# A change to a kernel

A Trainium2 kernel in raw Bass. Each change is traced through the code before it is run; then its result is given, and at the end why.

## The inputs

From the reference program:

~~~python
D_MODEL = 1024
BATCH = 1
SEQ = 256
DEPTH = 1
GRID_W = 64
NA_HEADS = 8
NA_HEAD_DIM = 64
NA_ROWS = 8
NA_COLS = 16
SWA_Q_HEADS = 8
SWA_KV_HEADS = 2
SWA_HEAD_DIM = 64
SWA_WINDOW = 128
SWA_BLOCK = 128
ROPE_THETA = 10000.0
N_EXPERTS = 32
TOP_K = 4
D_FF_EXPERT = 1024
SWIGLU_LIMIT = 7.0
SWIGLU_ALPHA = 1.702
EXPERT_BLOCK = 256
RMS_EPS = 1e-5
NA_WIDTH = NA_HEADS * NA_HEAD_DIM
SWA_Q_WIDTH = SWA_Q_HEADS * SWA_HEAD_DIM
SWA_KV_WIDTH = SWA_KV_HEADS * SWA_HEAD_DIM
IN_SIZES = (NA_WIDTH, NA_WIDTH, NA_WIDTH, SWA_Q_WIDTH, SWA_KV_WIDTH, SWA_KV_WIDTH, D_MODEL, D_MODEL)
D_IN = sum(IN_SIZES)
IN_SPLITS = tuple(int(v) for v in np.cumsum(IN_SIZES)[:-1])
kernel_name = 'hybrid_natten_swa_moe_encoder'
_drawn_inputs = setup_inputs
def setup_inputs(seed: int = 0) -> dict:
    key = jax.random.key(seed)
    ks = jax.random.split(key, 18)
    f32 = jnp.float32
    def nrm(k, shape, scale):
        return jax.random.normal(k, shape, f32) * scale
    return {
        'x': nrm(ks[0], (BATCH, SEQ, D_MODEL), 1.0),
        'norm1_g': 1.0 + nrm(ks[1], (DEPTH, D_MODEL), 0.02),
        'w_in': nrm(ks[2], (DEPTH, D_MODEL, D_IN), D_MODEL ** -0.5),
        'b_in': nrm(ks[3], (DEPTH, D_IN), 0.02),
        'na_rpb': nrm(ks[4], (DEPTH, NA_HEADS, 2 * NA_ROWS - 1, 2 * NA_COLS - 1), 0.5),
        'swa_sinks': nrm(ks[5], (DEPTH, SWA_Q_HEADS), 1.0),
        'w_up_a': nrm(ks[6], (DEPTH, NA_WIDTH, D_MODEL), NA_WIDTH ** -0.5),
        'w_up_b': nrm(ks[7], (DEPTH, SWA_Q_WIDTH, D_MODEL), SWA_Q_WIDTH ** -0.5),
        'w_out': nrm(ks[8], (DEPTH, D_MODEL, D_MODEL), D_MODEL ** -0.5),
        'norm2_g': 1.0 + nrm(ks[9], (DEPTH, D_MODEL), 0.02),
        'w_router': nrm(ks[10], (DEPTH, D_MODEL, N_EXPERTS), D_MODEL ** -0.5),
        'b_router': nrm(ks[11], (DEPTH, N_EXPERTS), 0.01),
        'w1': nrm(ks[12], (DEPTH, N_EXPERTS, D_MODEL, 2 * D_FF_EXPERT), D_MODEL ** -0.5),
        'b1': nrm(ks[13], (DEPTH, N_EXPERTS, 2 * D_FF_EXPERT), 0.02),
        'w2': nrm(ks[14], (DEPTH, N_EXPERTS, D_FF_EXPERT, D_MODEL), D_FF_EXPERT ** -0.5),
        'b2': nrm(ks[15], (DEPTH, N_EXPERTS, D_MODEL), 0.02),
        'final_g': 1.0 + nrm(ks[16], (D_MODEL,), 0.02),
    }
def setup_inputs(seed=0):
    import zlib
    import numpy as np
    out = dict(_drawn_inputs(seed))
    spreads = {}
    factors = {'swa_sinks': 64.0,
     'b1': 14.988,
     'b2': 17.365,
     'final_g': 23.39,
     'norm1_g': 3.84,
     'norm2_g': 4.646,
     'b_router': 5.13}
    for name, (base, spread) in spreads.items():
        noise = np.random.default_rng([zlib.crc32(name.encode()), seed]).standard_normal(out[name].shape)
        drawn = base * np.exp(spread * noise) if base else spread * noise
        out[name] = __import__('jax').numpy.asarray(drawn.astype(out[name].dtype))
    for name, factor in factors.items():
        out[name] = (out[name] * factor).astype(out[name].dtype)
    return out
~~~

## The kernel

This version passes the check below. Parts that the changes do not touch are left out, as marked.

~~~python
from contextlib import ExitStack
import numpy as np
import concourse.bass as bass
from concourse import mybir
F32 = mybir.dt.float32
BF16 = mybir.dt.bfloat16
I32 = mybir.dt.int32
ALU = mybir.AluOpType
ACT = mybir.ActivationFunctionType
AX = mybir.AxisListType
P = 128
D = 1024
T = 256
MT = T // P
KD = D // P
GRID_W, ROWS, NA_ROWS, NA_COLS = 64, 4, 8, 16
HEADS, DH = 8, 64
NA_W = HEADS * DH
KV_HEADS = 2
WINDOW = 128
THETA = 10000.0
E, TOPK, FF = 32, 4, 1024
LIMIT, ALPHA, EPS = 7.0, 1.702, 1e-5
D_IN = 3 * NA_W + NA_W + 2 * KV_HEADS * DH + 2 * D
SCALE = DH ** -0.5
CW = 256
SLOT_F = 2048
# ... lines 28 to 36 left out
CAP = 64
PARTS = 3
OVER = 16
OVER_MAX = T * TOPK // (CAP + 1)
NBC = E + OVER
# ... lines 42 to 51 left out
CONST = {}
# ... lines 53 to 57 left out
def shape_constants():
# ... lines 59 to 62 left out
    inv = (THETA ** (-np.arange(half, dtype=np.float32) / half)).astype(np.float32)
# ... lines 64 to 67 left out
    first = np.clip(col - NA_COLS // 2, 0, GRID_W - NA_COLS)[:, None]
# ... lines 69 to 81 left out
class Chain:
    def __init__(self, eng, sem):
        self.eng, self.sem, self.base, self.n = eng, sem, 0, 0
    def link(self, ins):
        ins.then_inc(self.sem, 1)
        self.n += 1
        self.eng.wait_ge(self.sem, self.base + self.n)
def build_block(nc, consts, vec_in, xT_in, norm1_g, w_in, b_in, na_rpb, swa_sinks, w_up_a, w_up_b, w_out,
                norm2_g, w_router, b_router, w1, b1, w2, b2, final_g, out):
    with ExitStack() as ctx:
        def sb(name, shape, dt=F32):
            return ctx.enter_context(nc.sbuf_tensor(name, shape, dt))
        def sem(name):
            return ctx.enter_context(nc.semaphore(name))
        ring = sb("ring", [P, 2 * PAIRS, SLOT_F])
        cst = sb("cst", [P, KEPT_W])
        x2n = sb("x2n", [P, MT, D])
        work = sb("work", [P, 3200])
        pairs = ring[:].rearrange("p (s two) n -> p s (two n)", two=2)
# ... lines 101 to 117 left out
        gate_s, sig_s, xgT = (cut(512 * n, 512) for n in range(3))
# ... lines 119 to 124 left out
        pick = cut(3072, 128).rearrange("p (m s) -> p m s", m=MT)
# ... lines 126 to 152 left out
        vec = sb("vec", [P, n_vec])
# ... lines 154 to 159 left out
        ssq = sb("ssq", [P, 3, MT])
        msq = sb("msq", [P, 3, MT])
        rstd = sb("rstd", [P, 3, MT])
        mx = sb("mx", [P, 2, 2])
        neg_mx = sb("neg_mx", [P, 2, 2])
        den = sb("den", [P, 2, 2])
        e_sink = sb("e_sink", [P, 2, 2])
        logT = cut(2816, T)
        logit = sb("logit", [P, MT, E + 4])
        left_over = sb("left_over", [P, MT, E + 4])
# ... lines 170 to 175 stand in the diff
        place = sb("place", [P, MT, NBC])
        share = sb("share", [P, MT, NBC])
        is_exp = sb("is_exp", [PARTS * E, NBC])
        shareT, placeT = gate_s[:, 0:T], sig_s[0:E, 0:T]
        extra = sb("extra", [E, 4])
        from_j = sb("from_j", [E, OVER])
        sel_off = sb("sel_off", [E, OVER])
        over = sb("over", [E, OVER])
        ctrl = sb("ctrl", [1, OVER + 1], I32)
        b1_pick = sb("b1_pick", [PARTS * E, CAP], BF16)
        bank = ctx.enter_context(nc.psum_tensor("bank", [P, 8, 512], F32))
        quarter = lambda b: bank[:, b, :].rearrange("p (a t) -> p a t", t=P)
        half_ = lambda b: bank[:, b, :].rearrange("p (a t) -> p a t", t=T)
        rank_done, consts_16 = sem("rank_done"), sem("consts_16")
# ... lines 190 to 195 left out
        kept_consts_landed = sem("kept_consts_landed")
# ... lines 197 to 201 left out
        half_used = sem("half_used")
        landed = [sem(f"chunk_landed{n}") for n in range(SLOTS + 1)]
        pair_landed = [[sem(f"pair_landed{par}_{c}") for c in range(W1_CH + W2_CH)] for par in range(2)]
        chunk_used = sem("chunk_used")
# ... lines 206 to 219 left out
        x2T_ready, x2_sq_ready, x2_summed = sem("x2T_ready"), sem("x2_sq_ready"), sem("x2_summed")
        x2_turned, x2n_ready, wr_ready, x2_ssq_done = sem("x2_turned"), sem("x2n_ready"), sem("wr_ready"), sem("x2_ssq_done")
        logT_done, logT_ready, log_done = sem("logT_done"), sem("logT_ready"), sem("log_done")
        top_ready, top_exp, chosen_ready, count_done = sem("top_ready"), sem("top_exp"), sem("chosen_ready"), sem("count_done")
# ... lines 224 to 229 stand in the diff
        scatT_done, scatT_ready, down_ready, scatter_done = sem("scatT_done"), sem("scatT_ready"), sem("down_ready"), sem("scatter_done")
        piece_landed = [sem(f"last_piece_landed{n}") for n in range(8)]
        z_done, square_act, act_out = sem("z_done"), sem("square_act"), sem("act_out")
        y_done, out_ready, out_stored = sem("y_done"), sem("out_ready"), sem("out_stored")
        def C(name):
            at = CONST[name]
            if at.start < KEPT_W:
                return cst[:, at]
            return attn_cst[:, at.start - KEPT_W:at.stop - KEPT_W]
        def slot_of(chunk):
            return (chunk - 1) % SLOTS if chunk else SLOTS
        def landings(chunk):
# ... lines 242 to 247 left out
        def pair_of(par, c):
            return c if par else BLK + c
        BLK = W1_CH + W2_CH
        LISTED = 9
# ... lines 252 to 260 left out
        BS, BT, BO, BK = 3, 5, 7, 3
        BF, BQ, BR = 4, 6, 7
        UPB = [4, 2, 0, 6]
        OUTB = [2, 3, 0]
# ... lines 265 to 270 stand in the diff
            w = ring[:, slot_of(c), :].rearrange("p (k n) -> p k n", n=CW)
            return w[:, 4 * kh:4 * kh + 4, a * P:(a + 1) * P]
        def h_block(kh, m):
# ... lines 274 to 279 stand in the diff
        @block.sync
        def _(sp):
            for n, ks in enumerate(FIRST):
                cols = slice(ks.start * CW, ks.stop * CW)
                sp.dma_start(xT[:, ks, :], xT_in[:, ks, :]).then_inc(xT_landed[n], 16)
# ... lines 285 to 293 left out
            def load_chunk(blk, c, par, used):
                sp.wait_ge(chunk_used, used)
                sp.dma_start(pairs[:, pair_of(par, c), :], pair_source(blk, c)).then_inc(pair_landed[par][c], 16)
            def pair_source(e, c, cols=slice(0, PAIR_F)):
                w, at = (w1, c) if c < W1_CH else (w2, c - W1_CH)
                return w[bass.ds(e, 1), :, at, cols].rearrange("e p n -> p (e n)")
            def load_half(blk, c, par, part, landed):
                cols = slice(part * SLOT_F, (part + 1) * SLOT_F)
                sp.dma_start(pairs[:, pair_of(par, c), cols], pair_source(blk, c, cols)).then_inc(landed, 16)
            for n in range(1, PRE):
                if n == SLOTS + 1:
                    load_chunk(0, 0, 0, 1)
                if n > SLOTS:
                    sp.wait_ge(chunk_used, n - SLOTS + 1)
                sp.dma_start(ring[:, slot_of(n), :], chunk_source(n)).then_inc(landed[slot_of(n)], 16)
                if n == 2:
                    sp.dma_start(attn_cst, consts[:, KEPT_W:]).then_inc(consts_landed, 16)
                    sp.dma_start(cst[:, P:], consts[:, P:KEPT_W]).then_inc(kept_consts_landed, 16)
# ... lines 312 to 333 left out
            sp.wait_ge(chunk_used, outp + 3)
            load_half(1, 5, 1, 0, half_landed[0])
            sp.wait_ge(chunk_used, PRE)
            load_half(1, 5, 1, 1, pair_landed[1][5])
            load_half(0, 5, 0, 0, pair_landed[0][5])
            for c in range(BLK):
# ... lines 340 to 342 left out
                sp.wait_ge(half_used, SPLIT.index(c) + 1)
                load_half(2, c, 0, 0, half_landed[2 + SPLIT.index(c)])
                sp.wait_ge(chunk_used, PRE + c + 1)
# ... lines 346 to 354 left out
            for c in range(BLK):
                if c == W1_CH:
                    sp.wait_ge(chunk_used, (E - 4) * BLK + PRE + BLK)
# ... lines 358 to 362 left out
                sp.wait_ge(chunk_used, (E - 3) * BLK + PRE + c + 1)
                for n, cols in LAST_CUTS[c]:
                    sp.dma_start(pairs[:, pair_of(1, c), cols], pair_source(E - 1, c, cols)).then_inc(piece_landed[n], 16)
            sp.wait_ge(chunk_used, PRE + (E - 1) * BLK + 1)
# ... lines 367 to 377 left out
            for m in range(MT):
                sp.wait_ge(out_ready, m + 1)
                sp.dma_start(out[0, m * P:(m + 1) * P, 0:512], x2n[:, m, 0:512]).then_inc(out_stored, 16)
            sp.wait_ge(out_stored, 2 * 16 * MT)
        @block.gpsimd
        def _(pool):
# ... lines 384 to 386 left out
            def power(n, tiles, count):
                pool.wait_ge(msq_ready, count)
                pool.tensor_tensor(rstd[:, n, tiles], msq[:, n, tiles], minus_half[:, tiles], ALU.pow).then_inc(rstd_ready, 1)
# ... lines 390 to 392 left out
            for hd in range(HEADS):
                v = na_bias[:, hd, :].rearrange("p (a c) -> p a c", c=GRID_W)
                mask = C("na_mask").rearrange("p (o c) -> p o c", o=1).to_broadcast([P, DR, GRID_W])
                pool.tensor_tensor(v, v, mask, ALU.add).then_inc(masked_bias, 1)
            pool.wait_ge(kept_consts_landed, 16)
            pool.tensor_copy(before_16[:], C("before")).then_inc(consts_16, 1)
            pool.memset(ones_16[:], 1.0).then_inc(consts_16, 1)
            def weight_sums(c):
                n, s = c - SEVEN_C, w_sums[:, c % 2]
                pool.wait_ge(landed[slot_of(c)], landings(c))
                if n >= 2:
                    pool.wait_ge(chunk_used, c - 1)
                pool.tensor_tensor(s[:, 0], w_block(c, 0, 0), w_block(c, 0, 1), ALU.subtract).then_inc(w_sum_ready, 1)
                pool.wait_ge(w_sum_ready, 4 * n + 1)
                pool.tensor_tensor(w_block(c, 0, 1), w_block(c, 0, 1), w_block(c, 1, 1), ALU.add).then_inc(w_sum_ready, 1)
# ... lines 408 to 418 left out
        def _(pe):
            def project_first():
# ... lines 421 to 429 left out
                last.then_inc(chunk_used, 1)
            def sum_squares():
                pe.wait_ge(ones_set, 1)
                pe.wait_ge(sq_sum_ready, 1)
                for m in range(MT):
                    last = pe.matmul(bank[:, BQ, m:m + 1], sq_sum[:, m * P:(m + 1) * P], ones[:, 0:1], start=True, stop=True)
                last.then_inc(ssq_done, 1)
# ... lines 437 to 445 left out
            def gate_products(c, part):
# ... lines 447 to 455 left out
                if part == 0:
                    pe.wait_ge(landed[slot_of(c)], landings(c))
# ... lines 458 to 466 left out
                else:
# ... lines 468 to 470 left out
                    product(dst[:, 2, :], s[:, 2], h_block(1, 1)).then_inc(chunk_used, 1)
            def project(c, turned):
# ... lines 473 to 475 left out
                pe.wait_ge(landed[slot_of(c)], landings(c))
# ... lines 477 to 500 left out
                last.then_inc(chunk_used, 1)
# ... lines 502 to 557 left out
            for n in range(N_UP):
# ... lines 559 to 568 left out
                pe.wait_ge(landed[slot_of(c)], landings(c))
# ... lines 570 to 573 left out
                last.then_inc(chunk_used, 1)
            def out_block(b, ks):
                c = N_IN + N_UP + b // 2
                w = ring[:, slot_of(c), :].rearrange("p (k n) -> p k n", n=CW)
                if ks[0] == 0:
                    pe.wait_ge(landed[slot_of(c)], landings(c))
                    if b >= 3:
                        pe.wait_ge(x2T_ready, b - 2)
                for k in ks:
                    if b < 3 and k in (0, 4):
                        pe.wait_ge(merged_ready, 2 if b == 2 else k // 4 + 1)
                    last = pe.matmul(half_(OUTB[b % 3])[:, 0, :], w[:, k, b % 2 * P:(b % 2 + 1) * P], merged[:, k, :],
                                     start=k == 0, stop=k == KD - 1)
                if ks[-1] == KD - 1:
                    last.then_inc(chunk_used if b % 2 else out_block_done, 1)
            def turn_x2(b):
                pe.wait_ge(x2T_ready, b + 1)
                for m in range(MT):
                    last = pe.matmul(bank[:, BY + 2 * m + b // 4, b % 4 * P:(b % 4 + 1) * P], xT[:, b, m * P:(m + 1) * P],
                                     C("ident"), start=b % 4 == 0, stop=False, skip_group_check=True)
                if b % 4 == 3:
                    last.then_inc(x2_turned, 1)
            def router_product(half):
                pe.wait_ge(wr_ready, 1)
                pe.wait_ge(x2T_ready, 4 * half + 4)
                for g in range(4):
                    last = pe.matmul(bank[E * g:E * (g + 1), LOG, 0:T], wr[:, 4 * half + g, :], xT[:, 4 * half + g, :],
                                     start=half == 0, stop=half == 1)
                if half:
                    last.then_inc(logT_done, 1)
            first, second = list(range(0, 4)), list(range(4, KD))
            out_block(0, first)
# ... lines 606 to 617 stand in the diff
                    last = pe.matmul(bank[:, SSQ, m:m + 1], sq_tile(b)[:, m * P:(m + 1) * P], ones[:, 0:1],
# ... lines 619 to 627 stand in the diff
            pe.wait_ge(logT_ready, 1)
            for m in range(MT):
                last = pe.matmul(bank[:, LOGN, m * E:(m + 1) * E], logT[:, m * P:(m + 1) * P], C("fold"),
                                 start=True, stop=True)
            last.then_inc(log_done, 1)
            for b in range(KD - 3, KD):
                turn_x2(b)
            parts = [(BG, 0), (BG, 1), (BU, 0), (BU, 1)]
            def add_b1(b, first=False):
                pe.wait_ge(b1_pick_ready, b + 1)
                if not first:
                    pe.wait_ge(scatT_ready, b + 1)
                for q, (bk, a) in enumerate(parts):
                    pe.matmul(bank[CAP * a:CAP * (a + 1), bk, :], b1_pick[:], b1_parts[:, q * 512:(q + 1) * 512],
                              start=True, stop=False)
            pe.wait_ge(b1_split, 1)
            pe.wait_ge(msq_ready, 2)
            add_b1(0, first=True)
            pe.wait_ge(chosen_ready, 1)
            pe.wait_ge(consts_16, 2)
            pe.matmul(bank[:, RANK, 0:E], before_16[:], chosen[:, 0, :], start=True, stop=True)
            pe.matmul(bank[:, RANK, E:2 * E], ones_16[:], chosen[:, 0, :], start=True, stop=False)
# ... lines 650 to 656 stand in the diff
                for m in tiles:
                    for a in range(2):
                        last = pe.matmul(bank[CAP * a:CAP * (a + 1), BX, :], pick[:, m, :],
                                         x2n[:, m, a * 512:(a + 1) * 512], start=m == 0, stop=m == 1)
                if MT - 1 in tiles:
                    last.then_inc(xg_done, 1)
            def turn(dst, src, n, done):
                for j in range(n):
                    last = pe.transpose(quarter(dst)[:, j, :], src(j), C("ident"))
                last.then_inc(done, 1)
            turn_gathered = lambda: turn(BX, lambda j: xg[:, j * P:(j + 1) * P], 4, xgT_done)
            def add_b2():
                pe.wait_ge(b2_landed, 16)
                for m in range(MT):
                    for a in range(2):
                        pe.matmul(bank[:, BY + 2 * m + a, :], shareT[b2_rows, m * P:(m + 1) * P],
                                  b2_sb[:, a * 512:(a + 1) * 512], start=False, stop=False, skip_group_check=True)
            def list_blocks(step):
                if step == 0:
                    pe.wait_ge(extra_ready, 1)
                    pe.wait_ge(down_ready, LISTED)
                    pe.matmul(bank[0:E, BH, 0:1], C("before")[0:E, 0:E], extra[:, 0:1],
                              start=True, stop=True).then_inc(start_done, 1)
                if step == 1:
                    pe.wait_ge(tr_ready, 1)
                    for m in range(MT):
                        pe.transpose(bank[:, BH, m * P:(m + 1) * P], share_rep[:, m].rearrange("p r e -> p (r e)"), C("ident"))
                        last = pe.transpose(bank[0:E, BH, (2 + m) * P:(3 + m) * P], place[:, m, 0:E], C("ident"))
                    last.then_inc(tr_done, 1)
                if step == 2:
                    pe.wait_ge(tr_ready, 2)
                    for m in range(MT):
                        tok = slice(m * P, (m + 1) * P)
                        pe.matmul(bank[:, BH, m * OVER:(m + 1) * OVER], placeT[:, tok], over[:], start=True, stop=False)
                        pe.matmul(bank[:, BH, m * OVER:(m + 1) * OVER], ones[0:E, :], sel_off[:], start=False, stop=True)
                        pe.matmul(bank[:, BH, (2 + m) * OVER:(3 + m) * OVER], shareT[0:E, tok], over[:], start=True, stop=True)
                    pe.matmul(bank[0:PARTS * E, BH, 6 * OVER:7 * OVER], C("groups")[0:E, :], over[:], start=True, stop=True)
                    pe.matmul(bank[0:1, BH, 4 * OVER:5 * OVER], C("expert")[0:E, :], over[:], start=True, stop=True)
                    pe.matmul(bank[0:1, BH, 5 * OVER:5 * OVER + 1], extra[:, 0:1], ones[0:E, 0:1],
                              start=True, stop=True).then_inc(list_done, 1)
            def scatter(closes=False):
                for m in range(MT):
                    for a in range(2):
                        rows = slice(CAP * a, CAP * (a + 1))
                        last = pe.matmul(bank[:, BY + 2 * m + a, :], scatT[rows, m * P:(m + 1) * P], down_s[rows, :],
                                         start=False, stop=closes, skip_group_check=True)
                    if closes:
                        last.then_inc(y_done, 1)
                if not closes:
# ... lines 706 to 719 stand in the diff
                        pe.wait_ge(pair_landed[par][k // 2], landings)
                    at = k % 2 * SLOT_F
                    kT = xgT[:, (k % 4) * P + k // 4 * CAP:(k % 4) * P + (k // 4 + 1) * CAP]
                    for q, (bk, a) in enumerate(parts):
                        last = pe.matmul(bank[CAP * a:CAP * (a + 1), bk, :], kT,
                                         pairs[:, pair_of(par, k // 2), at + q * 512:at + (q + 1) * 512],
                                         start=False, stop=k == D // P - 1)
                        if (k, q) == (D // P - 1, 1):
# ... lines 728 to 735 stand in the diff
                            add_b2()
            def turn_hidden(b, to):
                pe.wait_ge(hid_ready, b + 1)
                turn(to, lambda j: hid[:, j * P:(j + 1) * P], 4, hidT_done)
# ... lines 740 to 742 left out
            def scatter_previous(b):
                pe.wait_ge(down_ready, b)
                scatter()
            def gather_next(b, tiles=range(MT)):
# ... lines 747 to 759 stand in the diff
                turn_picked(b)
                if not first:
                    gather_next(b, [1])
                pe.wait_ge(hidT_ready, b + 1)
                inner_product(b, par, landings, range(0, 4), first=first)
                turn_next(b)
                inner_product(b, par, landings, range(4, 8), first=first)
            def inner_product(b, par, landings, fs, hidT=hidT, first=False, landed_at={}, to=BH):
                for f in fs:
# ... lines 769 to 771 left out
                    elif f % 4 == 0:
                        pe.wait_ge(pair_landed[par][c], landings)
                    at = f % 4 * D
                    fT = hidT[:, (f % 4) * P + f // 4 * CAP:(f % 4) * P + (f // 4 + 1) * CAP]
                    for a in range(2):
                        last = pe.matmul(bank[CAP * a:CAP * (a + 1), to, :], fT,
                                         pairs[:, pair_of(par, c), at + a * 512:at + (a + 1) * 512],
                                         start=f == 0, stop=f == FF // P - 1)
                    if f % 4 == 3:
                        last.then_inc(chunk_used, 1)
                    if first and f == 1:
# ... lines 783 to 793 stand in the diff
            with pe.Fori(0, LISTED // 2) as j:
                expert_block(2 * j + 1, 1, j * 16 + 16)
                pe.wait_ge(half_landed[2], 16)
                pe.wait_ge(half_landed[3], 16)
                expert_block(2 * j + 2, 0, j * 16 + 32)
            expert_block(LISTED, 1, LISTED // 2 * 16 + 16, listed=True)
            with pe.Fori(LISTED // 2 + 1, E // 2 - 1) as j:
                for par in range(2):
                    expert_block(2 * j + par, par, j * 16 + 16)
# ... lines 803 to 814 left out
            pe.wait_ge(pair_landed[0][BLK - 1], full)
# ... lines 816 to 823 left out
            with pe.If(n_over > 0):
                pe.wait_ge(down_ready, E)
# ... lines 826 to 832 left out
            pe.wait_ge(down_ready, n_over + E)
# ... lines 834 to 836 left out
        def _(dve):
            ch = Chain(dve, dve_step)
            def norm1():
                dve.wait_ge(vec_landed, 16)
                for n, ks in enumerate(FIRST):
                    dve.wait_ge(xT_landed[n], 16)
                    for k in range(ks.start, ks.stop):
                        g1 = vec[:, D_IN // P + k:D_IN // P + k + 1]
                        dve.tensor_scalar(xg1[:, k, :], xT[:, k, :], g1, None, ALU.mult).then_inc(xg1_ready, 1)
                dve.wait_ge(square_done, 3)
                dve.tensor_reduce(sq_sum, square[:].rearrange("p k t -> p t k"), AX.X, ALU.add).then_inc(sq_sum_ready, 1)
                dve.wait_ge(ssq_done, 1)
                dve.tensor_scalar(msq[:, 0, :], bank[:, BQ, 0:MT], 1.0 / D, EPS, ALU.mult, ALU.add).then_inc(msq_ready, 1)
# ... lines 850 to 855 left out
                dve.wait_ge(xg1_ready, KD)
                ch.link(dve.tensor_copy(kraw[:], half_(BR)[:, 0, :]))
                scale = kraw[:].rearrange("p (o t) -> p o t", o=1).to_broadcast([P, 2, T])
                for k in range(0, KD, 2):
                    dve.tensor_tensor(hT[:, k:k + 2, :], xg1[:, k:k + 2, :], scale, ALU.mult).then_inc(hT_scaled, 2)
            norm1()
            def read_projection(c):
                dve.wait_ge(chunk_used, c + 1)
# ... lines 864 to 895 left out
            def mix_first(c):
# ... lines 897 to 906 left out
                dve.tensor_tensor(gate_of(c, 1, 1), m5, mixed[:, 3], ALU.add).then_inc(gate_part_read, 1)
            def mix_second(c):
                dve.wait_ge(chunk_used, c + 1)
# ... lines 910 to 913 left out
                dve.tensor_tensor(gate_of(c, 0, 1), m3, mixed[:, 2], ALU.add).then_inc(gate_part_read, 1)
            def rotary():
# ... lines 916 to 926 left out
                dve.tensor_tensor(kraw[:], kraw[:], s, ALU.add).then_inc(k_turned, 1)
# ... lines 928 to 931 left out
            def softmax_front(u):
# ... lines 933 to 953 left out
                dve.tensor_scalar(neg_mx[:], mx[:], -1.0, None, ALU.mult).then_inc(max_ready, 1)
            def softmax_back(u):
# ... lines 956 to 959 left out
                if u >= 4:
                    dve.reciprocal(den[:], den[:]).then_inc(den_ready, 1)
                    return
                ch.link(dve.reciprocal(den[:], den[:]))
                for i in range(2):
                    inv = den[:, i, :].rearrange("p (m o) -> p m o", o=1).to_broadcast([P, MT, T])
# ... lines 966 to 999 left out
            def make_b1_pick(col):
                dve.tensor_copy(b1_pick[:], is_exp[:, col].to_broadcast([PARTS * E, CAP])).then_inc(b1_pick_ready, 1)
# ... lines 1002 to 1008 left out
            dve.tensor_tensor(wr, wr, g2.to_broadcast([P, KD, E]), ALU.mult).then_inc(wr_ready, 1)
            for hf in range(2):
# ... lines 1011 to 1013 left out
                dve.wait_ge(chunk_used, N_IN + 2 * hf + 1)
                dve.tensor_tensor(ga, ga, lifted(UPB[2 * hf]), ALU.mult)
                dve.wait_ge(chunk_used, N_IN + 2 * hf + 2)
                ch.link(dve.tensor_tensor(gb, gb, lifted(UPB[2 * hf + 1]), ALU.mult))
                dve.tensor_tensor(ga, ga, gb, ALU.add).then_inc(merged_ready, 1)
            def sum_squares(b):
                dve.wait_ge(x2_sq_ready, b + 1)
                if b > 1:
                    dve.wait_ge(x2_summed, b - 1)
                dve.tensor_tensor(sq_tile(0), sq_tile(0), sq_tile(b), ALU.add).then_inc(x2_summed, 1)
            for b in range(KD):
                if b % 2:
                    dve.wait_ge(chunk_used, N_IN + N_UP + b // 2 + 1)
# ... lines 1027 to 1036 stand in the diff
            dve.tensor_scalar(msq[:, 1, :], bank[:, SSQ, 0:MT], 1.0 / D, EPS, ALU.mult, ALU.add).then_inc(msq_ready, 1)
            dve.wait_ge(rstd_ready, 2)
            dve.wait_ge(log_done, 1)
            for m in range(MT):
                last = dve.scalar_tensor_tensor(out=logit[:, m, 0:E], in0=bank[:, LOGN, m * E:(m + 1) * E],
                                                scalar=rstd[:, 1, m:m + 1], in1=br_b[:], op0=ALU.mult, op1=ALU.add)
            ch.link(last)
# ... lines 1044 to 1050 stand in the diff
                                         imm_value=-UNLISTED)
# ... lines 1052 to 1086 stand in the diff
                ch.link(dve.tensor_tensor(extra[:, 1:2], extra[:, 1:2], extra[:, 2:3], ALU.add))
                dve.tensor_tensor(extra[:, 0:1], extra[:, 1:2], extra[:, 3:4], ALU.add).then_inc(extra_ready, 1)
            def list_blocks():
                every = share[:, :, 0:E].rearrange("p m (o e) -> p m o e", o=1).to_broadcast([P, MT, 4, E])
                dve.tensor_copy(share_rep, every)
                dve.wait_ge(start_done, 1)
                ch.link(dve.tensor_copy(extra[:, 1:2], bank[0:E, BH, 0:1]))
                ch.link(dve.tensor_scalar(from_j[:], C("over")[0:E, :], extra[:, 1:2], None, ALU.subtract))
                dve.tensor_scalar(sel_off[:], from_j[:], 0.0, None, ALU.is_ge)
                ch.link(dve.tensor_scalar(over[:], from_j[:], extra[:, 0:1], None, ALU.is_lt))
                ch.link(dve.tensor_tensor(over[:], over[:], sel_off[:], ALU.mult))
                ch.link(dve.tensor_scalar(from_j[:], from_j[:], 1.0, -float(CAP), ALU.add, ALU.mult))
                dve.tensor_tensor(sel_off[:], from_j[:], over[:], ALU.mult).then_inc(tr_ready, 1)
                dve.wait_ge(tr_done, 1)
                dve.tensor_copy(shareT, bank[:, BH, 0:T])
                dve.tensor_copy(placeT, bank[0:E, BH, T:2 * T]).then_inc(tr_ready, 1)
                dve.wait_ge(list_done, 1)
                lists = bank[:, BH, 0:4 * OVER].rearrange("p (a m j) -> p a m j", a=2, m=MT)
                dve.tensor_copy(place[:, :, E:NBC], lists[:, 0])
                dve.tensor_copy(share[:, :, E:NBC], lists[:, 1])
# ... lines 1107 to 1114 stand in the diff
                dve.wait_ge(chunk_used, used)
                dve.wait_ge(scatter_done, b + 1)
                dve.tensor_copy(down_s, bank[:, source, :]).then_inc(down_ready, 1)
            def expert_block(b, listed=False, place_in_order=None):
                one, nxt = bass.ds(b, 1), bass.ds(b + 1, 1)
                outer_used = b * BLK + PRE + W1_CH
                hT_bank, hT_to = BH, hidT
                if place_in_order == 1:
                    outer_used, hT_bank, hT_to = outer_used - 1, BG, xgT
                dve.wait_ge(scatT_done, b + 1)
                for m in range(MT):
                    last = dve.tensor_scalar(pick_g[:, m, :], C("slot"), place[:, m, one], share[:, m, one],
                                             ALU.is_equal, ALU.mult)
                last.then_inc(pick_g_ready, 1)
                dve.wait_ge(xg_done, b + 1)
                make_pick(nxt)
                if listed:
                    ch.base, ch.n = b * STEPS + chain[0], 0
                    list_blocks()
                    chain[0] += ch.n
                ch.base, ch.n = b * STEPS + chain[0], 0
                dve.wait_ge(gate_done, b + 1)
                dve.tensor_scalar(gate_s, bank[:, BG, :], LIMIT, None, ALU.min).then_inc(gate_ready, 1)
                dve.wait_ge(chunk_used, outer_used)
                ch.link(dve.tensor_scalar(bank[:, BU, :], bank[:, BU, :], LIMIT, -LIMIT, ALU.min, ALU.max))
                dve.wait_ge(gate_ready, b + 1)
                ch.link(dve.scalar_tensor_tensor(out=bank[:, BU, :], in0=bank[:, BU, :], scalar=1.0, in1=gate_s,
                                                 op0=ALU.add, op1=ALU.mult))
                dve.wait_ge(sigm_ready, b + 1)
                dve.tensor_tensor(hid, bank[:, BU, :], sig_s, ALU.mult).then_inc(hid_ready, 1)
# ... lines 1145 to 1173 left out
            def mean_square(m):
                dve.wait_ge(square_act, 2 * m + 2)
                dve.tensor_scalar(msq[:, 2, m:m + 1], ssq[:, 0, m:m + 1], ssq[:, 1, m:m + 1], EPS,
                                  ALU.add, ALU.add).then_inc(msq_ready, 1)
            def scale_out(m):
                dve.wait_ge(rstd_ready, 3 + m)
                dve.wait_ge(z_done, 2 * m + 2)
                dve.tensor_scalar(x2n[:, m, 0:512], x2n[:, m, 0:512], rstd[:, 2, m:m + 1], None,
                                  ALU.mult).then_inc(out_ready, 1)
# ... lines 1183 to 1193 left out
        def _(act):
            act.dma_start(vec[:], vec_in).then_inc(vec_landed, 16)
            act.dma_start(C("ident"), consts[:, CONST["ident"]]).then_inc(ident_landed, 16)
            for n, ks in enumerate(FIRST):
                act.wait_ge(xT_landed[n], 16)
                act.activation(square[:, ks, :], xT[:, ks, :], ACT.Square).then_inc(square_done, 1)
# ... lines 1200 to 1239 left out
            def read_gates(c):
                act.wait_ge(chunk_used, c + 1)
# ... lines 1242 to 1270 left out
            def copy_x2(a):
# ... lines 1272 to 1274 left out
                last.then_inc(x2n_ready, 1)
            for b in range(KD):
                act.wait_ge(x2T_ready, b + 1)
                if b >= 3:
                    act.wait_ge(x2_summed, b - 2)
                act.activation(sq_tile(b), xT[:, b, :], ACT.Square).then_inc(x2_sq_ready, 1)
                if b == 5:
                    copy_x2(0)
            copy_x2(1)
            act.wait_ge(top_ready, 1)
# ... lines 1285 to 1297 stand in the diff
                if not last_one:
                    copy_gathered(b + 1)
                act.wait_ge(scatT_done, b + 2)
                act.wait_ge(scatter_done, b + 1)
# ... lines 1302 to 1305 left out
            expert_block(E - 1, last_one=True)
# ... lines 1307 to 1322 left out
            for m in range(MT):
                act.wait_ge(rstd_ready, 3 + m)
                act.activation(x2n[:, m, 512:D], x2n[:, m, 512:D], ACT.Identity, scale=rstd[:, 2, m:m + 1]).then_inc(act_out, 1)
                act.wait_ge(act_out, m + 1)
                act.dma_start(out[0, m * P:(m + 1) * P, 512:D], x2n[:, m, 512:D]).then_inc(out_stored, 16)
_INS = ["x", "norm1_g", "w_in", "b_in", "na_rpb", "swa_sinks", "w_up_a", "w_up_b", "w_out", "norm2_g",
        "w_router", "b_router", "w1", "b1", "w2", "b2", "final_g"]
def tiles_of(inputs):
# ... lines 1331 to 1343 left out
    vec = np.concatenate([np.asarray(inputs[n])[0] for n in ("b_in", "norm1_g", "norm2_g")])
# ... lines 1345 to 1366 left out
~~~

## The check

Each version is built for the chip and then run in the instruction-level simulator with its race detector on. The run must end, and the outputs must be finite and agree with the reference within bounds. A version can fail by a data race, a semaphore race, a deadlock, NaN or inf, wrong values, a read of memory that it has not written, or a refusal by the build. The simulator fills memory that was never written with NaN and refuses most reads of bytes that still belong to an earlier tile. The race detector takes semaphore waits and drains, with what follows from them, as order. Queue order serves between TensorE's matmuls and transposes, except in the row-tile case below; on another engine it does not order a compute instruction's write after an earlier compute instruction's read, whatever the distance. It also counts as data races, when nothing orders them, two engines on one PSUM bank and 32-partition quadrant, reads included; two matmuls from different row tiles of one tiling mode into one bank and quadrant; and two Pool instructions in which different Q7 cores both read or both write the same 16 partitions, the cores being counted from each operand's start partition. A wait on an engine's compute instruction covers its earlier compute instructions. Most reads of SBUF or PSUM bytes last written under another tensor's name are refused, padding included.

## Change 1, to the kernel above

~~~diff
--- before.py
+++ after.py
@@ -170,6 +170,7 @@
         top8 = sb("top8", [P, MT, 8])
         neg_top = sb("neg_top", [P, MT])
         g_sum = sb("g_sum", [P, MT])
+        rstd_first = sb("rstd_first", [P, MT])
         chosen = sb("chosen", [P, MT, E], BF16)
         before_16 = sb("before_16", [P, P], BF16)
         ones_16 = sb("ones_16", [P, P], BF16)
@@ -224,6 +225,7 @@
         place_ready, extra_ready, start_done = sem("place_ready"), sem("extra_ready"), sem("start_done")
         tr_done, tr_ready, list_done, ctrl_ready = sem("tr_done"), sem("tr_ready"), sem("list_done"), sem("ctrl_ready")
         pick_ready, pick_g_ready, b1_pick_ready = sem("pick_ready"), sem("pick_g_ready"), sem("b1_pick_ready")
+        first_pick_ready, first_xgT_done, first_xgT_ready = sem("first_pick_ready"), sem("first_xgT_done"), sem("first_xgT_ready")
         xg_done, xg_ready, xgT_done, xgT_ready = sem("xg_done"), sem("xg_ready"), sem("xgT_done"), sem("xgT_ready")
         gate_done, gate_ready, sigm_ready, hid_ready = sem("gate_done"), sem("gate_ready"), sem("sigm_ready"), sem("hid_ready")
         hidT_done, hidT_ready = sem("hidT_done"), sem("hidT_ready")
@@ -265,6 +267,7 @@
         FIRST = [slice(0, 2), slice(2, 4), slice(4, KD)]
         BG, BU, BX, BH = 0, 1, 2, 3
         BY, LOG, LOGN, SSQ, RANK = 4, 1, 2, 0, 2
+        COUNT = 2 * E
         def bcast(v, at, n):
             return bass.AP(v.tensor, at, [[0, P], [1, n]])
         def w_block(c, kh, a):
@@ -274,6 +277,8 @@
             return hT[:, 4 * kh:4 * kh + 4, m * P:(m + 1) * P]
         def gate_bank(c, part):
             return (2 * (c - SEVEN_C) + part + 2) % 3
+        def first_xgT(k):
+            return bank[:, BH, k * CAP:(k + 1) * CAP]
         def projected(c, a):
             return half_(BF)[:, 1, :] if (c, a) == (0, 1) else half_(c % 3)[:, a, :]
         block = ctx.enter_context(nc.Block())
@@ -606,12 +611,6 @@
             out_block(1, first)
             out_block(0, second)
             out_block(1, second)
-            for b in range(2, KD):
-                out_block(b, first + second)
-                if b < KD - 1:
-                    turn_x2(b - 2)
-                if b == 5:
-                    router_product(0)
             def square_product(b):
                 pe.wait_ge(x2_sq_ready, b + 1)
                 for m in range(MT):
@@ -619,9 +618,15 @@
                                      start=b == 0 and m == 0, stop=b == KD - 1, skip_group_check=True)
                 if b == KD - 1:
                     last.then_inc(x2_ssq_done, 1)
-            pe.wait_ge(x2_summed, KD - 3)
+            for b in range(2, KD - 1):
+                out_block(b, first + second)
+                turn_x2(b - 2)
+                if b == 5:
+                    router_product(0)
+            out_block(KD - 1, first)
+            pe.wait_ge(x2_summed, KD - 2)
             square_product(0)
-            square_product(KD - 2)
+            out_block(KD - 1, second)
             router_product(1)
             square_product(KD - 1)
             pe.wait_ge(kept_consts_landed, 16)
@@ -650,7 +655,7 @@
             last = pe.matmul(bank[:, RANK, E:2 * E], before_16[:], chosen[:, 1, :], start=False, stop=True)
             last.then_inc(rank_done, 1)
             for m in range(MT):
-                last = pe.matmul(bank[0:E, BH, 0:1], chosen[:, m, :], ones_16[:, 0:1],
+                last = pe.matmul(bank[0:E, RANK, COUNT:COUNT + 1], chosen[:, m, :], ones_16[:, 0:1],
                                  start=m == 0, stop=m == 1)
             last.then_inc(count_done, 1)
             def gather(tiles=range(MT)):
@@ -706,14 +711,40 @@
                     last.then_inc(scatter_done, 1)
             LIST_K = [2, 4, 6]
             TURN_F = 4
-            def outer_product(b, par, landings, first=False, last_one=False, scatter_at=None, listed=False):
-                if not first:
-                    add_b1(b)
+            def gather_first(k):
+                pe.wait_ge(x2n_ready, k // 4 + 1)
+                for m in range(MT):
+                    if k == 0:
+                        pe.wait_ge((first_pick_ready, pick_ready)[m], 1)
+                    last = pe.matmul(first_xgT(k), x2n[:, m, k * P:(k + 1) * P], pick[:, m, :], start=m == 0, stop=m == 1)
+                last.then_inc(first_xgT_done if k < KD - 1 else xg_done, 1)
+            def outer_first():
+                gather_first(0)
+                for k in range(KD):
+                    if k < KD - 1:
+                        gather_first(k + 1)
+                    pe.wait_ge(first_xgT_ready, k + 1)
+                    if k % 2 == 0:
+                        pe.wait_ge(pair_landed[0][k // 2], 16)
+                    at = k % 2 * SLOT_F
+                    kT = xgT[:, (k % 4) * P + k // 4 * CAP:(k % 4) * P + (k // 4 + 1) * CAP]
+                    for q, (bk, a) in enumerate(parts):
+                        last = pe.matmul(bank[CAP * a:CAP * (a + 1), bk, :], kT,
+                                         pairs[:, pair_of(0, k // 2), at + q * 512:at + (q + 1) * 512],
+                                         start=False, stop=k == KD - 1)
+                        if (k, q) == (KD - 1, 1):
+                            last.then_inc(gate_done, 1)
+                    if k % 2:
+                        last.then_inc(chunk_used, 1)
+                    if k == 0:
+                        last.then_inc(half_used, 1)
+            def outer_product(b, par, landings, last_one=False, scatter_at=None, listed=False):
+                add_b1(b)
                 for k in range(D // P):
                     if k == scatter_at:
                         scatter_previous(b)
                     if k % 4 == 0:
-                        pe.wait_ge(xgT_ready, 2 * b + (k // 4 + 1))
+                        pe.wait_ge(xgT_ready, 2 * b + (k // 4 - 1))
                     if last_one and k // 2 == 3:
                         pe.wait_ge(piece_landed[k - 6], 16)
                     elif k % 2 == 0:
@@ -728,8 +759,6 @@
                             last.then_inc(gate_done, 1)
                     if k % 2:
                         last.then_inc(chunk_used, 1)
-                    if first and k == 0:
-                        last.then_inc(half_used, 1)
                     if listed and k in LIST_K:
                         list_blocks(LIST_K.index(k))
                         if k == LIST_K[-1]:
@@ -747,13 +776,14 @@
                 pe.wait_ge(pick_ready, b + 2)
                 gather(tiles)
             def turn_next(b):
-                pe.wait_ge(xg_ready, b + 2)
+                pe.wait_ge(xg_ready, b + 1)
                 turn_gathered()
             def expert_block(b, par, landings, first=False, listed=False):
-                outer_product(b, par, landings, first, listed=listed)
                 if first:
+                    outer_first()
                     gather_next(b)
                 else:
+                    outer_product(b, par, landings, listed=listed)
                     scatter_previous(b)
                     gather_next(b, [0])
                 turn_hidden(b, BH)
@@ -783,11 +813,6 @@
                         last.then_inc(half_used, 1)
             pe.sem_inc(scatT_done, 1)
             pe.sem_inc(scatter_done, 1)
-            pe.wait_ge(pick_ready, 1)
-            pe.wait_ge(x2n_ready, MT)
-            gather()
-            pe.wait_ge(xg_ready, 1)
-            turn_gathered()
             pe.wait_ge(half_landed[1], 16)
             expert_block(0, 0, 16, first=True)
             pe.wait_ge(half_landed[0], 16)
@@ -1027,10 +1052,10 @@
                 else:
                     dve.wait_ge(out_block_done, b // 2 + 1)
                 dve.tensor_tensor(xT[:, b, :], xT[:, b, :], half_(OUTB[b % 3])[:, 0, :], ALU.add).then_inc(x2T_ready, 1)
-                if 2 <= b < KD - 2:
+                if 2 <= b < KD - 1:
                     sum_squares(b - 1)
                 if b == KD - 2:
-                    sum_squares(b - 1)
+                    sum_squares(b)
             dve.wait_ge(logT_done, 1)
             dve.tensor_copy(logT[:], bank[:, LOG, 0:T]).then_inc(logT_ready, 1)
             dve.wait_ge(x2_ssq_done, 1)
@@ -1044,7 +1069,6 @@
             for m in range(MT):
                 last = dve.max(top8[:, m, :], logit[:, m, 0:E])
             ch.link(last)
-            dve.tensor_scalar(neg_top[:], top8[:, :, 0], -1.0, None, ALU.mult).then_inc(top_ready, 1)
             ch.link(dve.memset(top8[:, :, TOPK:8], UNLISTED))
             for m in range(MT):
                 last = dve.match_replace(out=left_over[:, m, :], in_to_replace=top8[:, m, :], in_values=logit[:, m, :],
@@ -1052,35 +1076,48 @@
             ch.link(last)
             dve.tensor_tensor(chosen[:], left_over[:, :, 0:E], logit[:, :, 0:E], ALU.not_equal).then_inc(chosen_ready, 1)
             dve.wait_ge(chosen_ready, 1)
+            ch.link(dve.tensor_tensor(rstd_first[:], rstd[:, 1, :], chosen[:, :, 0], ALU.mult))
+            dve.wait_ge(rank_done, 1)
+            dve.wait_ge(kept_consts_landed, 16)
+            rank = bank[:, RANK, 0:MT * E].rearrange("p (m e) -> p m e", m=MT)
+            for m in range(MT):
+                dve.tensor_scalar(pick[:, m, :], C("slot")[:, 0:CAP], rank[:, m, 0:1], rstd_first[:, m:m + 1],
+                                  ALU.is_equal, ALU.mult).then_inc((first_pick_ready, pick_ready)[m], 1)
+            dve.tensor_scalar(neg_top[:], top8[:, :, 0], -1.0, None, ALU.mult).then_inc(top_ready, 1)
             ch.link(dve.tensor_scalar(place[:, :, 0:E], chosen[:], 1.0, FAR, ALU.subtract, ALU.mult))
-            dve.wait_ge(rank_done, 1)
-            rank = bank[:, RANK, 0:MT * E].rearrange("p (m e) -> p m e", m=MT)
             dve.tensor_tensor(place[:, :, 0:E], rank, place[:, :, 0:E], ALU.add).then_inc(place_ready, 1)
             dve.wait_ge(place_ready, 1)
-            dve.wait_ge(kept_consts_landed, 16)
             def make_pick(col):
                 for m in range(MT):
                     last = dve.tensor_scalar(pick[:, m, :], C("slot")[:, 0:CAP], place[:, m, col], rstd[:, 1, m:m + 1],
                                              ALU.is_equal, ALU.mult)
                 last.then_inc(pick_ready, 1)
-            make_pick(bass.ds(0, 1))
+            def scale_first(ks):
+                for k in ks:
+                    if k < KD - 1:
+                        dve.wait_ge(first_xgT_done, k + 1)
+                    else:
+                        dve.wait_ge(xg_done, 1)
+                    at = (k % 4) * P + k // 4 * CAP
+                    dve.tensor_scalar(xgT[:, at:at + CAP], first_xgT(k), vec[:, D_IN // P + KD + k:D_IN // P + KD + k + 1], None,
+                                      ALU.mult).then_inc(first_xgT_ready, 1)
             def scale_gathered(b):
-                dve.wait_ge(xgT_done, b + 1)
+                dve.wait_ge(xgT_done, b)
                 g2 = vec[:, D_IN // P + KD:D_IN // P + 2 * KD].rearrange("p (a j) -> p j a", a=2)
                 for a in range(2):
                     cols = lambda v: v.rearrange("p (j a s) -> p j a s", j=4, a=2)[:, :, a, :]
                     dve.tensor_tensor(cols(xgT), cols(bank[:, BX, :]),
                                       g2[:, :, a:a + 1].to_broadcast([P, 4, CAP]), ALU.mult).then_inc(xgT_ready, 1)
-            dve.memset(place[:, :, E:NBC], -1.0)
-            dve.wait_ge(top_exp, 1)
-            ch.link(dve.tensor_tensor(share[:, :, 0:E], share[:, :, 0:E], chosen[:], ALU.mult))
-            ch.link(dve.tensor_reduce(g_sum[:], share[:, :, 0:E], AX.X, ALU.add))
-            ch.link(dve.reciprocal(g_sum[:], g_sum[:]))
-            inv = g_sum[:].rearrange("p (m o) -> p m o", o=1).to_broadcast([P, MT, E])
-            ch.link(dve.tensor_tensor(share[:, :, 0:E], share[:, :, 0:E], inv, ALU.mult))
+            def make_shares():
+                dve.wait_ge(top_exp, 1)
+                ch.link(dve.tensor_tensor(share[:, :, 0:E], share[:, :, 0:E], chosen[:], ALU.mult))
+                ch.link(dve.tensor_reduce(g_sum[:], share[:, :, 0:E], AX.X, ALU.add))
+                ch.link(dve.reciprocal(g_sum[:], g_sum[:]))
+                inv = g_sum[:].rearrange("p (m o) -> p m o", o=1).to_broadcast([P, MT, E])
+                ch.link(dve.tensor_tensor(share[:, :, 0:E], share[:, :, 0:E], inv, ALU.mult))
             def count_blocks():
                 dve.wait_ge(count_done, 1)
-                count = bank[0:E, BH, 0:1]
+                count = bank[0:E, RANK, COUNT:COUNT + 1]
                 dve.tensor_scalar(extra[:, 1:2], count, float(CAP), None, ALU.is_gt)
                 ch.link(dve.tensor_scalar(extra[:, 2:3], count, float(2 * CAP), None, ALU.is_gt))
                 dve.tensor_scalar(extra[:, 3:4], count, float(3 * CAP), None, ALU.is_gt)
@@ -1107,8 +1144,12 @@
                 dve.tensor_copy(is_exp[:, E:NBC], bank[0:PARTS * E, BH, 6 * OVER:7 * OVER])
                 dve.tensor_copy(ctrl[:], bank[0:1, BH, 4 * OVER:5 * OVER + 1]).then_inc(ctrl_ready, 1)
                 dve.wait_ge(ctrl_ready, 1)
+            dve.memset(place[:, :, E:NBC], -1.0)
+            scale_first(range(0, 3))
+            make_shares()
+            scale_first(range(3, 5))
             count_blocks()
-            scale_gathered(0)
+            scale_first(range(5, KD))
             chain = [ch.n]
             STEPS = 2
             def down(b, used, source=BH):
@@ -1285,13 +1326,11 @@
             for m in range(MT):
                 last = act.activation(share[:, m, 0:E], logit[:, m, 0:E], ACT.Exp, bias=neg_top[:, m:m + 1])
             last.then_inc(top_exp, 1)
-            def copy_gathered(b, first=False):
+            def copy_gathered(b):
                 act.wait_ge(xg_done, b + 1)
-                if not first:
-                    act.wait_ge(hid_ready, b)
+                act.wait_ge(hid_ready, b)
                 act.activation(xg, bank[:, BX, :], ACT.Identity).then_inc(xg_ready, 1)
             act.sem_inc(scatT_ready, 1)
-            copy_gathered(0, first=True)
             def expert_block(b, last_one=False):
                 act.wait_ge(gate_ready, b + 1)
                 act.activation(sig_s, gate_s, ACT.Sigmoid, scale=ALPHA).then_inc(sigm_ready, 1)
~~~

### Trace

1. The hunks in order.
 - New SBUF `rstd_first` [P, MT].
 - New semaphores `first_pick_ready`, `first_xgT_done`, `first_xgT_ready`.
 - `COUNT = 64`, a column in a PSUM bank.
 - `first_xgT(k)`: columns 64k to 64k+63 of bank `BH` = 3.
 - Out-projection loop: block 7 is split, `square_product(0)` moves between its halves, `square_product(KD - 2)` goes.
 - Expert counts move from bank 3 to bank `RANK` = 2, column 64.
 - New `gather_first` and `outer_first`; `outer_product` loses `first`; `xgT_ready` and `xg_ready` thresholds drop by 2 and 1.
 - The initial gather and turn before expert 0 go.
 - DVE folds squares up to block 6.
 - DVE builds `pick` for expert 0 straight from `rank`; `neg_top` moves later; `scale_first`, `make_shares` and `count_blocks` are interleaved.
 - ACT loses `copy_gathered(0, first=True)`.

2. Sum of squares: can the new count be reached? DVE calls `sum_squares(b - 1)` for b = 2..6, which gives tiles 1..5, then `sum_squares(6)` at b = 6. That makes six increments of `x2_summed`, and PE waits `KD - 2` = 6. ACT's square of tile 6 needs `x2_summed` 4, which tiles 1..4 supply; tile 7 needs 5. `sum_squares(6)` itself needs `x2_sq_ready` 7, which needs `x2T_ready` 7, incremented by the add just before it. Block 6 is completed by PE before the wait. No cycle.

3. Does splitting block 7 hurt a bank? `OUTB[7 % 3]` is bank 3, while `square_product(0)` writes bank 0. Block 5 used bank 0, and DVE read it before `x2T_ready` 6, earlier than the sixth `x2_summed`. The open group in bank 3 is untouched by a start in bank 0, since the Trainium skill's PSUM page says that `first_mm` clears only the bank containing the output. Tiles 0..6 are in the sum, and `square_product(KD - 1)` adds tile 7. Closed.

4. The new place of the counts. PE issues
 `last = pe.matmul(bank[:, RANK, E:2 * E], ...)`, `last.then_inc(rank_done, 1)`, and then, with no wait,
 `last = pe.matmul(bank[0:E, RANK, COUNT:COUNT + 1], chosen[:, m, :], ones_16[:, 0:1], ...)` for m = 0, 1, then `count_done`.
 The columns are disjoint: ranks take 0..63, the count takes 64. The start flag clears bits, not data, and no rank matmul follows, so values are safe. Is the bank shared with a reader? DVE does `dve.wait_ge(rank_done, 1)`, `dve.wait_ge(kept_consts_landed, 16)`, then `dve.tensor_scalar(pick[:, m, :], C("slot")[:, 0:CAP], rank[:, m, 0:1], ...)`, where `rank = bank[:, RANK, 0:MT * E]`. That scalar is read from bank 2 on all 128 partitions, quadrant 0 included.

5. Does any line order those reads against the count matmuls? `rank_done` is carried by the last rank matmul, so it covers that one and earlier PE work, not the two count matmuls behind it. `count_done` is waited on only in `count_blocks`, which runs after both picks, the `place` add and five `scale_first` trips. In the other direction PE has no wait between `rank_done` and the counts, so the counts are not held for the DVE. `kept_consts_landed` says nothing about PE. PE writes bank 2 quadrant 0 while DVE may read bank 2 quadrant 0, nothing between. The same holds for `dve.tensor_tensor(place[:, :, 0:E], rank, ...)`. The Trainium skill's PSUM page says two engines on one bank × quadrant collide even at disjoint columns. In the earlier code the counts were in bank 3, apart from the rank reads. This is a bank conflict by the check's own rule.

6. First gather in bank 3. `outer_first` runs `gather_first(0)`, then at k = 0 `gather_first(1)`, and only then `pe.wait_ge(first_xgT_ready, 1)`. `gather_first(1)` waits only `x2n_ready` 1. DVE waits `first_xgT_done` 1 and reads `first_xgT(0)`, bank 3 columns 0..63, all partitions. PE's second gather writes bank 3 columns 64..127, all partitions. Is the write held until the read is over? No: the `first_xgT_ready` wait comes after it. Middle trip, k = 3: PE has seen `first_xgT_ready` 3 from trip 2, so reads 0..2 are over, then writes `first_xgT(4)` while DVE may read `first_xgT(3)`. Last overlap, k = 6: `gather_first(7)` against the read of slice 6. All eight slices share bank 3, so every trip has the same unordered pair.

7. Expert 0's data. `rstd_first` is rstd times `chosen[:, :, 0]`, so a token that did not choose expert 0 gets weight zero even where its rank equals a slot. `ch.link` orders it before the pick. The pick operands are SBUF plus one PSUM and one SBUF pointer scalar, both fp32 with start partition 0. `scale_first` writes `xgT` at `(k % 4) * P + k // 4 * CAP`, the address `kT` reads, and scales by `norm2_g` column k, matching the chunk of x2n gathered. Values come out the same.

8. Renumbered semaphores. Expert 1 at k = 0 waits `xgT_ready` 2·1 − 1 = 1, at k = 4 waits 2; `scale_gathered(1)` waits `xgT_done` 1, from the first `turn_next(0)`, which waits `xg_ready` 1 from `copy_gathered(1)`. `xg_done` 1 comes from `gather_first(7)`; `pick_ready` 1 from the m = 1 pick, 2 from `make_pick(nxt)`. These agree. `half_used` is still incremented after k = 0, and `chunk_used` after every odd k.

9. Deadlock: `make_shares` waits `top_exp`; ACT needs `top_ready`, incremented before `scale_first`. DVE's scales 0..2 need gathers 0..2, which wait for `first_xgT_ready` at most 1. Chunk loads and `half_landed` do not depend on these. `turn_hidden(0, BH)` writes bank 3 after `first_xgT_ready` 8, so it is ordered. No cycle is visible. ACT's remaining lines and the sq_tile layout are left out and not needed.

10. Weighing. The counts in bank 2 (step 5) are met first, on the first read of the ranks; the rolling gather in bank 3 (step 6) repeats the fault seven times. Neither depends on a hidden line, since both the PE and DVE sequences are printed and no wait lies in between. Nothing else found changes values, hangs, or is refused. The forecast is a data race by PSUM bank conflict between TensorE writes and VectorE reads.

Verdict before the run: it fails with a data race (chance of passing: 4 in 100).

### Result

The version failed with a data race.

~~~text
PsumBankConflict: PSUM bank conflict (core 0): DVE READ(bank) and the earlier PE WRITE(bank) both use PSUM bank 2, partitions 0-31, and nothing orders them: the earlier instruction is PE instruction #651 and engine DVE is only synchronized with PE instructions through #649.
Prior Instruction I-1308 :  PE Matmult out=[dt.float32@bank_set+1088:[[4096, 32], [1, 1]]] in=[dt.bfloat16@ones_16_set:[[128, 128], [1, 1]], dt.bfloat16@chosen_set+32:[[64, 128], [1, 32]]] start_tensor_calc=False stop_tensor_calc=True tile_size=(128, 32) tile_position=(0, 0)  update:S[count_done]++1
Current Instruction I-2637 : DVE TensorScalarPtr wait:S[kept_consts_landed]>=16 out=[dt.float32@work_set+3072:[[3200, 128], [1, 64]]] in=[dt.float32@cst_set+256:[[529, 128], [1, 64]], dt.float32@bank_set+1024:[[4096, 128], [1, 1]], dt.float32@rstd_first_set:[[2, 128], [1, 1]]] op0=AluOpType.is_equal reverse0=False op1=AluOpType.mult reverse1=False apply_transpose=False is_tensor_scalar_addr=False is_scalar_tensor_tensor=False is_tensor_tensor_scan=False negate_second_output=False  update:S[first_pick_ready]++1
~~~

## Trying a fix

Steps 4 and 5 found it: PE #651 is the second count matmul, byte 1088 of bank 2; DVE, synchronized through #649 by `rank_done`, reads `rank` at 1024. The rank reads need `count_done`. Step 6's bank 3 pair needs each gather behind the previous slice's read.

~~~diff
--- before.py
+++ after.py
@@ -722,7 +722,7 @@
                 gather_first(0)
                 for k in range(KD):
+                    pe.wait_ge(first_xgT_ready, k + 1)
                     if k < KD - 1:
                         gather_first(k + 1)
-                    pe.wait_ge(first_xgT_ready, k + 1)
                     if k % 2 == 0:
                         pe.wait_ge(pair_landed[0][k // 2], 16)
@@ -1079,4 +1079,5 @@
             ch.link(dve.tensor_tensor(rstd_first[:], rstd[:, 1, :], chosen[:, :, 0], ALU.mult))
             dve.wait_ge(rank_done, 1)
+            dve.wait_ge(count_done, 1)
             dve.wait_ge(kept_consts_landed, 16)
             rank = bank[:, RANK, 0:MT * E].rearrange("p (m e) -> p m e", m=MT)
~~~

`count_done` puts both count matmuls before every rank read. Gather k + 1 now follows `first_xgT_ready` k + 1, so bank 3 alternates strictly between PE and DVE, and the scale of slice k + 1 may still run beside product k. No increment changes, and neither wait depends on later work of its own engine. The remaining risk is an alias or threshold in the left-out lines that the first race hid. Chance of passing: 88 in 100.

The patched version passed the check.

The run confirms that both orders satisfy the check and that no further fault appears; it tested neither edit alone, and the patched version was not run on a chip. The patch cures the fault. It gives up the overlap of gather k + 1 with the scale of slice k, and holds the first pick behind the counts. The cause's "byte 1088 of bank 2" is wrong: 1088 is an fp32 element offset in `bank`, column 64 of bank 2.

## Why change 1 failed

The deciding rule is the check's: two engines on one PSUM bank and 32-partition quadrant need an order, reads included, and disjoint columns do not help. It decides the counts, and by the code the rolling gather as well. Before the change the counts went to `BH`, apart from the rank reads, and there was no rolling gather.

A chip is exposed too: the Trainium skill's PSUM page says the hardware does not arbitrate, and colliding reads mostly return wrong data with an error. Whether the accesses would overlap in time was not run.

The trace in hindsight. The forecast was right, by the real cause. Step 5 decided it.

Step 6 has a false statement: "every trip has the same unordered pair". The gather stands under `if k < KD - 1`, so trips 0 to 6 have it and trip 7 does not; step 10's "seven times" is the right count.

Step 9 also says too much in "Chunk loads and `half_landed` do not depend on these". The printed `load_half(2, c, 0, 0, half_landed[2 + SPLIT.index(c)])` stands behind a wait for `half_used`, which `outer_first` increments after product 0, and that product waits for `first_xgT_ready` 1. These loads are for expert 2, for which PE waits only later, so they close no cycle.

That second fault, the rolling gather in bank 3, was not reached by the failing run. In the patched version gather k + 1 follows the wait for `first_xgT_ready` k + 1, so the read of slice k is over before bank 3 is written again. No run reported this fault.

The patched version passed with the renumbered semaphores, the places in `xgT` and the first expert's weights as the change made them, which bears out the no-deadlock and value findings of steps 7 to 9 for it.

To carry over. When a matmul output moves into another PSUM bank, list the reads and writes by other engines in that bank and the same 32-partition quadrants, and check that waits order each of them either after the moved matmul or before it, whatever columns it takes.
